# A change to a kernel

A Trainium2 kernel in Tile. Each change is traced through the code before it is run; then its result is given, and at the end why.

## The inputs

From the reference program:

~~~python
D_MODEL = 1024
BATCH = 1
SEQ = 1024
DEPTH = 1
HEAD_DIM = 64
N_HEADS_A = 4
N_HEADS_C = 4
N_HEADS_D = 4
CONV_CH = 4 * HEAD_DIM
CONV_K = 3
MIX_WIDTH = (N_HEADS_A + N_HEADS_C + N_HEADS_D) * HEAD_DIM + CONV_CH
N_GROUPS = MIX_WIDTH // HEAD_DIM
BLOCK = 128
CMP_LEN = 32
CMP_STRIDE = 16
CMP_HIDDEN = 256
SEL_BLOCK = 64
N_SELECT = 16
NSA_WINDOW = 512
N_NSA_BRANCH = 3
DILATED_CONFIGS = ((128, 1), (512, 4), (2048, 16))
D_FF = -(-(8 * D_MODEL) // (3 * 256)) * 256
A_COLS = N_HEADS_A * HEAD_DIM + 6 * HEAD_DIM + N_NSA_BRANCH * N_HEADS_A
IN_COLS = A_COLS + 3 * CONV_CH + 3 * N_HEADS_C * HEAD_DIM + 3 * N_HEADS_D * HEAD_DIM
NEG_INF = -1e30
FORCE_SCORE = 1e6
RMS_EPS = 1e-6
kernel_name = 'hybrid_nsa_conv_stickbreak_dilated'
_drawn_inputs = setup_inputs
def setup_inputs(seed: int = 0) -> dict:
    key = jax.random.key(seed)
    ks = jax.random.split(key, 23)
    L = DEPTH
    hd = HEAD_DIM
    def nrm(k, shape, scale):
        return jax.random.normal(k, shape, jnp.float32) * scale
    def gain(k, shape):
        return 1.0 + 0.02 * jax.random.normal(k, shape, jnp.float32)
    return {
        'x': nrm(ks[0], (BATCH, SEQ, D_MODEL), 1.0),
        'g_mix': gain(ks[1], (L, D_MODEL)),
        'w_in': nrm(ks[2], (L, D_MODEL, IN_COLS), D_MODEL ** -0.5),
        'b_gate': nrm(ks[3], (L, N_NSA_BRANCH * N_HEADS_A), 0.1),
        'g_q_nsa': gain(ks[4], (L, hd)),
        'g_k_cmp': gain(ks[5], (L, hd)),
        'g_k_slc': gain(ks[6], (L, hd)),
        'g_k_win': gain(ks[7], (L, hd)),
        'pe_k_cmp': nrm(ks[8], (L, CMP_LEN, hd), 0.1),
        'pe_v_cmp': nrm(ks[9], (L, CMP_LEN, hd), 0.1),
        'w1_k_cmp': nrm(ks[10], (L, CMP_LEN * hd, CMP_HIDDEN), (CMP_LEN * hd) ** -0.5),
        'w2_k_cmp': nrm(ks[11], (L, CMP_HIDDEN, hd), CMP_HIDDEN ** -0.5),
        'w1_v_cmp': nrm(ks[12], (L, CMP_LEN * hd, CMP_HIDDEN), (CMP_LEN * hd) ** -0.5),
        'w2_v_cmp': nrm(ks[13], (L, CMP_HIDDEN, hd), CMP_HIDDEN ** -0.5),
        'conv_w': nrm(ks[14], (L, CONV_K, CONV_CH), CONV_K ** -0.5),
        'g_q_dil': gain(ks[15], (L, hd)),
        'g_k_dil': gain(ks[16], (L, hd)),
        'g_out': gain(ks[17], (L, MIX_WIDTH)),
        'w_out': nrm(ks[18], (L, MIX_WIDTH, D_MODEL), MIX_WIDTH ** -0.5),
        'g_ffn': gain(ks[19], (L, D_MODEL)),
        'w_gate': nrm(ks[20], (L, D_MODEL, D_FF), D_MODEL ** -0.5),
        'w_up': nrm(ks[21], (L, D_MODEL, D_FF), D_MODEL ** -0.5),
        'w_down': nrm(ks[22], (L, D_FF, D_MODEL), D_FF ** -0.5),
    }
def setup_inputs(seed=0):
    import zlib
    import numpy as np
    out = dict(_drawn_inputs(seed))
    spreads = {}
    factors = {'b_gate': 2.952,
     'g_q_nsa': 8.0,
     'g_k_cmp': 8.0,
     'g_k_slc': 8.0,
     'g_k_win': 8.0,
     'pe_k_cmp': 6.846,
     'g_q_dil': 8.0,
     'g_k_dil': 7.491,
     'g_out': 3.803,
     'g_ffn': 5.057}
    for name, (base, spread) in spreads.items():
        noise = np.random.default_rng([zlib.crc32(name.encode()), seed]).standard_normal(out[name].shape)
        drawn = base * np.exp(spread * noise) if base else spread * noise
        out[name] = jnp.asarray(drawn.astype(out[name].dtype))
    for name, factor in factors.items():
        out[name] = (out[name] * factor).astype(out[name].dtype)
    return out
~~~

## The kernel

This version passes the check below. Parts that the changes do not touch are left out, as marked.

~~~python
import math
from contextlib import ExitStack
import concourse.bass as bass
import concourse.tile as tile
from concourse import mybir
from concourse._compat import with_exitstack
from concourse.masks import make_identity
F32 = mybir.dt.float32
F32R = mybir.dt.float32r
AF = mybir.ActivationFunctionType
OP = mybir.AluOpType
PSUM = bass.MemoryType.PSUM
DRAM = bass.MemoryType.DRAM
T = 1024
D = 1024
NT = T // 128
KT = D // 128
HD = 64
NF = 22
NBLK = 63
EPS = 1e-6
BIG = 1e30
GELU_C = 2.0 * math.sqrt(2.0 / math.pi)
@with_exitstack
def hybrid(ctx, tc, x, gmix, wa1, wa2, wkv, wcv, wd, wc, bgate, gcols, pe, w1, w2,
           convw, gout, wout, gffn, wgate, wup, wdown, c_wa, c_wsp, c_wd, c_wc, c_ind, out):
    nc = tc.nc
    cst = ctx.enter_context(tc.tile_pool(name="cst", bufs=1))
    xp_ = ExitStack()
    xp = xp_.enter_context(tc.tile_pool(name="xp", bufs=1, reuse_waits="tile"))
    wq_ = ExitStack()
    main = wq_.enter_context(tc.tile_pool(name="wp", bufs=1, side="right", reuse_waits="tile"))
    smq = wq_.enter_context(tc.tile_pool(name="smq", bufs=1, side="right", reuse_waits="tile"))
    pp_ = ExitStack()
    ppr = pp_.enter_context(tc.tile_pool(name="ppr", bufs=1, space=PSUM, reuse_waits="tile"))
    dram = ctx.enter_context(tc.tile_pool(name="dram", bufs=1, space=DRAM))
    mixd = dram.tile([8, 128, T], F32, name="mixd")
    nc.scalar.preload_act_table_set("natural_log_exp_and_others")
    ident = cst.tile([128, 128], F32, name="ident")
    make_identity(nc, ident)
    gcol = cst.tile([128, 6], F32, name="gcol")
    gsc = cst.tile([128, 6], F32, name="gsc")
    go = cst.tile([128, KT], F32, name="go")
    cvw = cst.tile([128, 2, 3], F32, name="cvw")
    pet = cst.tile([128, 2, 16], F32, name="pet")
    bgt = cst.tile([128, 12], F32, name="bgt")
    ind = cst.tile([128, 1], F32, name="ind")
    half = cst.tile([128, 16], F32, name="half")
    nc.vector.memset(half, -0.5)
    epst = cst.tile([128, 1], F32, name="epst")
    nc.vector.memset(epst, EPS)
    one1 = cst.tile([128, 1], F32, name="one1")
    nc.vector.memset(one1, 1.0)
    blk1 = cst.tile([128, 128], F32, name="blk1")
# ... lines 55 to 57 left out
    gates = cst.tile([128, NT, 12], F32, name="gates")
    wct = cst.tile([128, 4, 120], F32, name="wct")
    def rsq(dst, ss, n, inv):
        m = sm.tile([128, 16], F32, tag="rsqm", bufs=4, name="rsqm")
        nc.vector.tensor_scalar(m[:, :n], ss, inv, EPS, op0=OP.mult, op1=OP.add)
        nc.gpsimd.tensor_tensor(dst, m[:, :n], half[:, :n], op=OP.pow)
    def f(ap):
        return ap.bitcast(F32)
    def split(dst_hi, dst_lo, raw, eng=None):
        if eng is nc.gpsimd:
            nc.gpsimd.tensor_copy(dst_hi, raw)
        else:
            nc.scalar.activation(dst_hi, raw, AF.Copy)
        nc.gpsimd.tensor_tensor(dst_lo, raw, f(dst_hi), op=OP.subtract)
    WS = 536
    def whl(name):
        return main.tile([128, WS], F32R, tag="whl", bufs=12, name=name)
    def wraw():
        return main.tile([128, WS], F32, tag="raw", bufs=3, name="raw")
    def urgent(fn):
        def g(*a, **k):
            with tc.high_priority():
                return fn(*a, **k)
        return g
    def load_w(src, n, groups, eng=None):
        if isinstance(groups, int):
            groups = [(k, groups) for k in range(0, KT, groups)]
        res = {}
        for k0, kp in groups:
            m = kp * n
            raw = wraw()
            nc.sync.dma_start(raw[:, :m].rearrange("p (k n) -> p k n", n=n), src[:, k0:k0 + kp, :])
            hi, lo = whl("whi"), whl("wlo")
            split(hi[:, :m], lo[:, :m], raw[:, :m], eng)
            for k in range(kp):
                c = slice(k * n, (k + 1) * n)
                res[k0 + k] = (hi[:, c], lo[:, c])
        return res
    att = ExitStack()
    sm = att.enter_context(tc.tile_pool(name="sm", bufs=1, reuse_waits="tile"))
    pat = pp_.enter_context(tc.tile_pool(name="pat", bufs=1, space=PSUM, reuse_waits="tile"))
    def Stile():
        return smq.tile([128, 1024], F32, tag="QK", bufs=10, name="St")
    def S2(name="S"):
        return sm.tile([128, 512], F32, tag="S2", bufs=10, name=name)
    def Ttile():
        return pat.tile([128, 512], F32, tag="T", bufs=2, name="Tp")
    def SPt():
        return pat.tile([128, 512], F32, tag="SP", bufs=3, name="SPp")
    def Ot():
        return pat.tile([128, 512], F32, tag="O", bufs=1, name="Op")
    def PRt():
        return ppr.tile([128, 512], F32, tag="PR", bufs=2, name="PRp")
    XH = xp.tile([128, KT, T], F32R, tag="X", bufs=2, name="XH")
    XL = xp.tile([128, KT, T], F32R, tag="X", bufs=2, name="XL")
    def normed_rows(src, gbc, tmp):
        ss = sm_small.tile([128, 4], F32, tag="ss", bufs=4, name="ss")
        n = D // len(src)
        for i, s in enumerate(src):
            nc.scalar.activation(tmp[:, i * n:(i + 1) * n], s, AF.Square, accum_out=ss[:, i:i + 1])
        if len(src) == 2:
            nc.vector.tensor_tensor(ss[:, 0:1], ss[:, 0:1], ss[:, 1:2], op=OP.add)
        m = sm_small.tile([128, 2], F32, tag="ssm", bufs=4, name="ssm")
        nc.vector.tensor_scalar(m[:, 0:1], ss[:, 0:1], 1.0 / D, EPS, op0=OP.mult, op1=OP.add)
        nc.gpsimd.tensor_tensor(ss[:, 2:3], m[:, 0:1], half[:, 0:1], op=OP.pow)
        for i, s in enumerate(src):
            c = slice(i * n, (i + 1) * n)
            nc.vector.scalar_tensor_tensor(tmp[:, c], s, ss[:, 2:3], gbc[:, c], op0=OP.mult, op1=OP.mult)
    def norm_transpose(src, gbc, t, H, L, tmp, tpool):
        normed_rows([src], gbc, tmp)
        for j in range(2):
            tp = tpool()
            for i in range(4):
                k = 4 * j + i
                nc.tensor.transpose(tp[:, i * 128:(i + 1) * 128], tmp[:, k * 128:(k + 1) * 128], ident)
            tv = tp.rearrange("p (k n) -> p k n", n=128)
            hv = H[:, 4 * j:4 * j + 4, t * 128:(t + 1) * 128]
            nc.scalar.activation(hv, tv, AF.Copy)
            nc.vector.tensor_tensor(L[:, 4 * j:4 * j + 4, t * 128:(t + 1) * 128], tv, f(hv), op=OP.subtract)
    sm_small = cst
    xts = []
    gbc = smq.tile([128, T], F32, tag="QK", bufs=10, name="gbc")
    wA2 = {}
    wraws = []
    for t in range(NT):
        xt = smq.tile([128, T], F32, tag="QK", bufs=10, name="xt")
        nc.sync.dma_start(xt, x[t * 128:(t + 1) * 128, :])
        xts.append(xt)
        if t == 0:
            nc.sync.dma_start(gbc, bass.AP(tensor=gmix.tensor, offset=gmix.offset, ap=[[0, 128], [1, D]]))
        if t < 2:
            wr = sm.tile([128, 2 * T], F32, tag="V", bufs=2, name="wr")
            nc.sync.dma_start(wr[:, :4 * 268].rearrange("p (k n) -> p k n", n=268), wa2[:, 4 * t:4 * t + 4, :])
            wraws.append(wr)
    for dst, src in ((bgt, bgate), (gcol, gcols), (ind, c_ind)):
        nc.sync.dma_start(dst, src)
    nc.vector.tensor_copy(gsc, gcol)
    nc.vector.tensor_scalar(gsc[:, 0:1], gcol[:, 0:1], -1.0 / 8.0, None, op0=OP.mult)
    nc.vector.tensor_scalar(gsc[:, 4:5], gcol[:, 4:5], -1.0 / 8.0, None, op0=OP.mult)
    for k0 in range(0, KT, 2):
        hi, lo = whl("whi"), whl("wlo")
        split(hi, lo, wraws[k0 // 4][:, (k0 % 4) * 268:(k0 % 4 + 2) * 268])
        for k in range(2):
            c = slice(k * 268, (k + 1) * 268)
            wA2[k0 + k] = (hi[:, c], lo[:, c])
    wKV = {}
    for k0 in (0, 4):
        raw = S2("kvr")
        nc.sync.dma_start(raw.rearrange("p (k n) -> p k n", n=128), wkv[:, k0:k0 + 4, :])
        kvt = [sm.tile([128, 512], F32R, tag="S2", bufs=10, name="kv") for _ in range(2)]
        split(kvt[0], kvt[1], raw)
        for k in range(4):
            wKV[k0 + k] = tuple(z[:, k * 128:(k + 1) * 128] for z in kvt)
    for t in range(NT):
        tmp = sm.tile([128, T], F32, tag="W", bufs=2, name="xn")
        norm_transpose(xts[t], gbc, t, XH, XL, tmp, Ttile)
    def mm3(ps, a, b, first, last):
        nc.tensor.matmul(ps, a[0], b[0], start=first, stop=False)
        nc.tensor.matmul(ps, a[0], b[1], start=False, stop=False)
        nc.tensor.matmul(ps, a[1], b[0], start=False, stop=last)
    pend = []
    def tick(n=1):
        for e in list(pend):
            e[0] -= n
            if e[0] <= 0:
                pend.remove(e)
                e[1]()
    def proj_tok(w, n, evac):
        for t in range(NT):
            tick()
            ps = PRt()
            c = slice(t * 128, (t + 1) * 128)
            for k in range(KT):
                mm3(ps[:, :n], (XH[:, k, c], XL[:, k, c]), w[k], k == 0, k == KT - 1)
            with tc.high_priority():
                evac(t, ps)
    def proj_T(w, evac):
        for h in range(2):
            tick()
            ps = PRt()
            c = slice(h * 512, (h + 1) * 512)
            for k in range(KT):
                mm3(ps, w[k], (XH[:, k, c], XL[:, k, c]), k == 0, k == KT - 1)
            with tc.high_priority():
                evac(h, ps)
    def qktile(name):
        return (smq.tile([128, T], F32R, tag="QK", bufs=10, name=name + "h"),
                smq.tile([128, T], F32R, tag="QK", bufs=10, name=name + "l"))
    def vtile(name):
        return sm.tile([128, NT, 2, 128], F32R, tag="V", bufs=2, name=name)
    def v_evac(V, t, src):
        hv = V[:, t, :, 0:64]
        nc.scalar.activation(hv, src, AF.Copy)
        nc.vector.tensor_tensor(V[:, t, :, 64:128], src, f(hv), op=OP.subtract)
    def tk2(name):
        return sm.tile([128, 512], F32, tag="tk", bufs=4, name=name)
    def heads_norm(raw, nh, dst_view, src_view, r_view):
        sq = tk2("sq")
        nc.scalar.activation(sq[:, :nh * 64], raw, AF.Square)
        ss = sm.tile([128, 16], F32, tag="hss", bufs=4, name="hss")
        nc.vector.tensor_reduce(ss[:, :nh], sq[:, :nh * 64].rearrange("p (h d) -> p h d", d=64),
                                axis=mybir.AxisListType.X, op=OP.add)
        rsq(ss[:, 8:8 + nh], ss[:, :nh], nh, 1.0 / HD)
        nc.vector.tensor_tensor(dst_view, src_view, r_view(ss[:, 8:8 + nh]), op=OP.mult)
    @urgent
    def hi_lo(dst, c, src, sc):
        nc.scalar.activation(dst[0][:, c], src, AF.Copy, scale=sc)
        nc.vector.scalar_tensor_tensor(dst[1][:, c], src, sc, f(dst[0][:, c]), op0=OP.mult, op1=OP.subtract)
    class Pairs:
        def __init__(self, dests):
            self.dests = dests
            self.pend = []
        def add(self, t, tile_):
            self.pend.append((t, tile_))
            if len(self.pend) < 2:
                return
            grp, self.pend = self.pend, []
            pend.append([3, lambda: self.flush(grp)])
        def flush(self, grp):
            t0 = grp[0][0]
            for i, (dst, sc) in enumerate(self.dests):
                tp = PRt()
                for j in range(4):
                    s = grp[j // 2][1]
                    o = j % 2 * 256 + i * 128
                    nc.tensor.transpose(tp[:, j * 128:(j + 1) * 128], s[:, o:o + 128], ident)
                hi_lo(dst, slice(t0 * 128, (t0 + 4) * 128), tp, sc)
    def bc(ap, n):
        return ap[:, :, None].to_broadcast([128, ap.shape[1], n])
    def normed(pr):
        hold = {}
        def ev(t, ps):
            if t % 2 == 0:
                hold["raw"] = tk2("raw")
            raw = hold["raw"]
            c = slice(t % 2 * 256, t % 2 * 256 + 256)
            nc.scalar.activation(raw[:, c], ps[:, :256], AF.Copy)
            if t % 2:
                rv = raw.rearrange("p (h d) -> p h d", d=64)
                heads_norm(raw, 8, rv, rv, lambda r: bc(r, 64))
                pr.add(t - 1, raw)
        return ev
    def v_T(V):
        def ev(h, ps):
            raw = tk2("vraw")
            nc.scalar.activation(raw, ps, AF.Copy)
            tp = PRt()
            for j in range(4):
                nc.tensor.transpose(tp[:, j * 128:(j + 1) * 128], raw[:, j * 128:(j + 1) * 128], ident)
            tv = tp.rearrange("p (t h d) -> p t h d", h=2, d=64)
            hv = V[:, 4 * h:4 * h + 4, :, 0:64]
            nc.scalar.activation(hv, tv, AF.Copy)
            nc.vector.tensor_tensor(V[:, 4 * h:4 * h + 4, :, 64:128], tv, f(hv), op=OP.subtract)
        return ev
    load_u = urgent(load_w)
    def proj_dil(hp):
        Q, K, V = qktile("dq"), qktile("dk"), vtile("VD")
        proj_tok(load_u(wd[hp][:, :, 0:256], 256, 2), 256, normed(Pairs([(Q, gsc[:, 4:5]), (K, gsc[:, 5:6])])))
        proj_T(load_u(wd[hp][:, :, 256:384], 128, 4), v_T(V))
        return Q, K, V
    def proj_stick(hp):
        Q, K, V = qktile("cq"), qktile("ck"), vtile("VC")
        for i, (dst, sc) in enumerate(((Q, 0.125), (K, 1.0))):
            proj_T(load_u(wc[hp][:, :, 128 * i:128 * i + 128], 128, 4),
                   lambda h, ps: hi_lo(dst, slice(h * 512, (h + 1) * 512), ps, sc))
        proj_T(load_u(wc[hp][:, :, 256:384], 128, 4), v_T(V))
        return Q, K, V
    ks, kw = qktile("ks"), qktile("kw")
    q01, q23 = qktile("q01"), qktile("q23")
    VA = vtile("VA")
    prk = Pairs([(ks, gsc[:, 2:3]), (kw, gsc[:, 3:4])])
    kraw = {}
    def ev_a2(t, ps):
        if t % 2 == 0:
            kraw["r"] = tk2("rawk")
        raw = kraw["r"]
        nc.scalar.activation(raw[:, t % 2 * 128:t % 2 * 128 + 128], ps[:, :128], AF.Copy)
        v_evac(VA, t, ps[:, 128:256].rearrange("p (h d) -> p h d", d=64))
        g = sm.tile([128, 12], F32, tag="gt", bufs=2, name="gt")
# ... lines 297 to 311 left out
    for dst, src in ((pet, pe), (wct, c_wc), (go, gout), (cvw, convw)):
        nc.sync.dma_start(dst, src)
    KK, VV = Stile(), Stile()
    def ev_kv(h, ps):
        o = h * 512
        for r0, dst in ((0, KK), (64, VV)):
            src = ps[r0:r0 + 64, :]
            nc.scalar.activation(dst[0:64, o:o + 512], src, AF.Copy)
            if h == 0:
                nc.vector.tensor_copy(dst[64:128, 0:496], src[:, 16:512])
            else:
                nc.vector.tensor_copy(dst[64:128, 496:1008], src)
    proj_T(wKV, ev_kv)
    kcT = cst.tile([128, 64], F32, name="kcT")
    vcHL = cst.tile([64, 128], F32R, name="vcHL")
    for z, src in ((0, KK), (1, VV)):
        BL = Stile()
        bv = BL[:, :16 * 63].rearrange("p (l n) -> p l n", n=63)
        sv = bass.AP(tensor=src.tensor, offset=src.offset, ap=[src.ap[0], [1, 16], [16, 63]])
        nc.vector.tensor_tensor(bv, sv, pet[:, z, :, None].to_broadcast([128, 16, 63]), op=OP.add)
        ps = [SPt(), SPt()]
# ... lines 333 to 350 left out
        w2t = sm.tile([128, 512], F32, tag="S2", bufs=10, name="w2t")
# ... lines 352 to 356 left out
        if z == 0:
            kc = sm.tile([128, 512], F32, tag="S2", bufs=10, name="kc")
            ss = sm.tile([128, 16], F32, tag="hss", bufs=4, name="hss")
# ... lines 360 to 371 left out
    proj_tok(load_w(wa1, 256, 2), 256, normed(Pairs([(q01, gsc[:, 0:1]), (q23, gsc[:, 0:1])])))
    def qk_pair(Q, K, qt, c0, n):
        ps = [SPt(), SPt()]
        qc = slice(qt * 128, (qt + 1) * 128)
        kc_ = slice(c0, c0 + n)
        for i, (a, b) in enumerate(((0, 0), (0, 1), (1, 0))):
            for h in range(2):
                r = slice(h * 64, (h + 1) * 64)
                nc.tensor.matmul(ps[h][:, :n], Q[a][r, qc], K[b][r, kc_], start=i == 0, stop=i == 2)
        return ps
    def chunks(j0, L):
        res = []
        c = j0
        while c < L:
            w = min(512, L - c)
            res.append((c, w, max(256, w)))
            c += w
        return res
    def reduce_min(S, ps, W, mm, first):
        nc.vector.tensor_tensor_reduce(S, ps, W, op0=OP.add, op1=OP.min, scale=1.0,
                                       scalar=3e38 if first else mm, accum_out=mm)
    def evac_T(tp, ranges, zero=None):
        ph = sm.tile([128, 512], F32R, tag="pth", bufs=2, name="pth")
        pl = sm.tile([128, 512], F32R, tag="ptl", bufs=2, name="ptl")
        for rows, c0, c1 in ranges:
            nc.scalar.activation(ph[:rows, c0:c1], tp[:rows, c0:c1], AF.Copy)
            nc.vector.tensor_tensor(pl[:rows, c0:c1], tp[:rows, c0:c1], f(ph[:rows, c0:c1]), op=OP.subtract)
        if zero is not None:
            nc.gpsimd.memset(f(ph[:, zero:zero + 128]), 0.0)
            nc.gpsimd.memset(f(pl[:, zero:zero + 128]), 0.0)
        return ph, pl
    def pv(o, items, first=True, last=True):
        n = len(items)
        for g in range(0, n, 2):
# ... lines 406 to 425 left out
    def o_evac(o, writes):
        tmp = sm.tile([128, 256], F32, tag="otmp", bufs=2, name="otmp")
        nc.scalar.activation(tmp[64:128, :], o[64:128, :256], AF.Copy)
        for dst, c0, c1 in writes:
            nc.vector.tensor_tensor(dst, o[0:64, c0:c1], tmp[64:128, c0:c1], op=OP.add)
    def mixtile():
        return sm.tile([128, 256], F32, tag="MO", bufs=2, name="MO")
    def qtmp(name):
        return smq.tile([128, T], F32, tag="QK", bufs=10, name=name)
    stores = []
    def finish(k8, c0, n, m, tmp):
        nc.scalar.activation(tmp, m, AF.Square)
        for h in range(0, n, 512):
# ... lines 439 to 443 left out
        nc.scalar.activation(tmp, tmp, AF.Exp, scale=-0.5)
        nc.vector.tensor_tensor(m, m, tmp, op=OP.mult)
# ... lines 446 to 448 left out
    def flush_stores():
        while stores:
            nc.sync.dma_start(*stores.pop(0))
    def tk():
        return sm.tile([128, 256], F32, tag="otmp", bufs=2, name="tk")
    def attn_nsa(hp, Q):
        Wt = [sm.tile([128, T], F32, tag="W", bufs=2, name="W") for _ in range(2)]
        Wsp = [sm.tile([128, 128], F32, tag="Wsp", bufs=2, name="Wsp") for _ in range(2)]
# ... lines 457 to 459 left out
        for qt in range(NT):
            if qt % 2 == 0:
                MO = mixtile()
            L = 128 * (qt + 1)
# ... lines 464 to 481 left out
            def small():
                return (sm.tile([128, 2], F32, tag="mm", bufs=6, name="mm"),
                        sm.tile([128, 4], F32, tag="ll", bufs=6, name="ll"))
            def branch(b, K, chs, special, first):
                mm, ll = small()
                S = [[], []]
# ... lines 488 to 507 left out
            Sc = sm.tile([128, 2, 64], F32, tag="Sc", bufs=2, name="Sc")
# ... lines 509 to 512 left out
            for h in range(2):
                reduce_min(Sc[:, h, :63], ps[h][:, :63], wct[:, 2 * hp + h, 8 * (7 - qt):8 * (7 - qt) + 63],
                           mm[:, h:h + 1], True)
            norm(0, [[Sc[:, 0, :63]], [Sc[:, 1, :63]]], mm, ll)
            tp = Ttile()
            for h in range(2):
                nc.tensor.transpose(tp[:63, h * 128:(h + 1) * 128], Sc[:, h, :63], ident)
            ph, pl = evac_T(tp, [(63, 0, 256)])
            nc.tensor.matmul(o[:, :256], vcHL[:63, :], ph[:63, :256], start=True, stop=False)
            nc.tensor.matmul(o[:, :256], vcHL[:63, :], pl[:63, :256], start=False, stop=False)
            pv(o, branch(1, ks, chunks(0, L), False, False), first=False, last=False)
            wch = chunks(0, L) if qt < 4 else [(j0, 384, 384), (j0 + 384, 256, 256)]
            pv(o, branch(2, kw, wch, qt >= 4, False), first=False)
            mv = MO[:, qt % 2 * 128:qt % 2 * 128 + 128]
            o_evac(o, [(mv[h * 64:(h + 1) * 64, :], h * 128, (h + 1) * 128) for h in range(2)])
            if qt % 2:
                finish(hp, qt * 128 - 128, 256, MO, tk())
    def pv_heads(P, V, qp, k8):
        MO = mixtile()
        for h in range(2):
            o = Ot()
            items = []
            for k in range(2 * qp + 2):
                ci, c = k // 4, slice((k % 4) * 128, (k % 4 + 1) * 128)
                items.append((P[h, 0, ci][:, c] if k <= 2 * qp else None, P[h, 1, ci][:, c], V[:, k, h, :]))
            pv(o, items)
            o_evac(o, [(MO[h * 64:(h + 1) * 64, :], 0, 256)])
        finish(k8, qp * 256, 256, MO, tk())
    def attn_dil(hp, Q, K, V):
        Wt = [sm.tile([128, T], F32, tag="W", bufs=2, name="W") for _ in range(2)]
        for h in range(2):
            nc.sync.dma_start(Wt[h], c_wd[2 * hp + h])
        for qp in range(NT // 2):
            P = {}
            mm = sm.tile([128, 4], F32, tag="mm", bufs=6, name="mm")
            ll = sm.tile([128, 8], F32, tag="ll", bufs=6, name="ll")
            two = qp >= 2
            for j in range(2):
                qt = 2 * qp + j
                L = 128 * (qt + 1)
                w0 = 128 * (7 - qt)
                chs = chunks(0, L)
                for ci, (c0, w, n) in enumerate(chs):
                    ps = qk_pair(Q, K, qt, c0, n)
                    for h in range(2):
                        P[h, j, ci] = S2()
                        reduce_min(P[h, j, ci][:, :w], ps[h][:, :w], Wt[h][:, w0 + c0:w0 + c0 + w],
                                   mm[:, 2 * h + j:2 * h + j + 1], ci == 0)
                for h in range(2):
                    i = 2 * h + j
                    for ci, (c0, w, n) in enumerate(chs):
                        S = P[h, j, ci][:, :w]
# ... lines 565 to 569 left out
            for h in range(2):
                for j in range(2):
                    for ci, (c0, w, n) in enumerate(chunks(0, 128 * (2 * qp + j + 1))):
                        S = P[h, j, ci][:, :w]
                        nc.vector.tensor_scalar(S, S, ll[:, 2 * h + j:2 * h + j + 1], None, op0=OP.mult)
            pv_heads(P, V, qp, 6 + hp)
    def attn_stick(hp, Q, K, V):
        for qp in range(NT // 2):
            P = {}
            car = {}
            for ci in range(qp // 2, -1, -1):
                for j in range(2):
                    qt = 2 * qp + j
                    c0 = ci * 512
                    w = min(512, 128 * (qt + 1) - c0)
                    diag = ci == qp // 2
                    ps = qk_pair(Q, K, qt, c0, max(256, w))
                    for h in range(2):
                        z = ps[h][:, :w]
                        S = P[h, j, ci] = S2()
                        S = S[:, :w]
# ... lines 591 to 594 left out
                        if diag:
                            nc.gpsimd.affine_select(S[:, w - 128:w], S[:, w - 128:w], pattern=[[-1, 128]],
                                                    compare_op=OP.is_gt, fill=0.0, base=0, channel_multiplier=1)
                        R = S2("R")
                        nc.vector.tensor_tensor_scan(R[:, :w][:, ::-1], one1.to_broadcast([128, w]), S[:, ::-1],
                                                     initial=0.0 if diag else car[h, j],
                                                     op0=OP.mult, op1=OP.add)
                        if ci:
                            car[h, j] = sm.tile([128, 1], F32, tag="car", bufs=8, name="car")
                            nc.gpsimd.tensor_copy(car[h, j], R[:, 0:1])
                        nc.vector.tensor_tensor(S, z, R[:, :w], op=OP.subtract)
                        if diag:
                            nc.gpsimd.affine_select(S[:, w - 128:w], S[:, w - 128:w], pattern=[[-1, 128]],
                                                    compare_op=OP.is_gt, fill=-BIG, base=0, channel_multiplier=1)
                        nc.scalar.activation(S, S, AF.Exp)
            pv_heads(P, V, qp, 4 + hp)
    def conv(i):
        y, cu = qtmp("cy"), qtmp("cu")
        hs = [slice(h * 512, (h + 1) * 512) for h in range(2)]
        w = load_u(wcv[3 * i], 128, 4)
        proj_T(w, lambda h, ps: nc.scalar.activation(y[:, hs[h]], ps, AF.Copy))
        w = load_u(wcv[3 * i + 1], 128, 4)
        proj_T(w, lambda h, ps: nc.vector.tensor_tensor(cu[:, hs[h]], ps, y[:, hs[h]], op=OP.mult))
        nc.scalar.activation(y, cu, AF.Copy, scale=cvw[:, i, 2:3])
        for s in (1, 2):
            nc.vector.scalar_tensor_tensor(y[:, s:], cu[:, :T - s], cvw[:, i, 2 - s:3 - s], y[:, s:],
                                           op0=OP.mult, op1=OP.add)
        w = load_u(wcv[3 * i + 2], 128, 4)
        proj_T(w, lambda h, ps: nc.vector.tensor_tensor(y[:, hs[h]], ps, y[:, hs[h]], op=OP.mult))
        finish(2 + i, 0, T, y, cu)
    def gained(k, dst, tile_, c=slice(0, T)):
        nc.sync.dma_start(tile_, mixd[k][:, c])
        nc.scalar.activation(dst[0], tile_, AF.Copy, scale=go[:, k:k + 1])
        nc.vector.scalar_tensor_tensor(dst[1], tile_, go[:, k:k + 1], f(dst[0]), op0=OP.mult, op1=OP.subtract)
    tick(9)
    attn_nsa(0, q01)
    attn_nsa(1, q23)
    for i in range(2):
        conv(i)
    qkv = proj_dil(0)
    tick(9)
    attn_dil(0, *qkv)
    qkv = proj_dil(1)
    tick(9)
    attn_dil(1, *qkv)
    qkv = proj_stick(0)
    tick(9)
    attn_stick(0, *qkv)
    qkv = proj_stick(1)
    tick(9)
    attn_stick(1, *qkv)
    flush_stores()
    MH = xp.tile([128, KT, T], F32R, tag="X", bufs=2, name="MH")
    ML = xp.tile([128, KT, T], F32R, tag="X", bufs=2, name="ML")
    for k in (0, 1, 2, 3, 6, 7, 4):
        gained(k, (MH[:, k, :], ML[:, k, :]), qtmp("gm"))
    X2 = []
    for h in range(2):
        for p in range(NT // 2):
            v = qtmp("x2").rearrange("p (a n) -> p a n", a=2)
            src = x[p * 256:(p + 1) * 256, h * 512:(h + 1) * 512]
            nc.sync.dma_start(v, src.rearrange("(a p) n -> p a n", p=128))
            X2.append(v)
    def x2(t, h):
        return X2[h * (NT // 2) + t // 2][:, t % 2, :]
    CH = ((0, 256), (256, 256), (512, 256), (768, 256))
    def out_stage(c0, n, ks_, groups, mh, ml, eng):
        w = load_u(wout[:, :, c0:c0 + n], n, groups, eng)
        for t in range(NT):
            ps = PRt()
            c = slice(t * 128, (t + 1) * 128)
            for k in ks_:
                mm3(ps[:, :n], (mh(k)[:, c], ml(k)[:, c]), w[k], k == ks_[0], k == ks_[-1])
            xv = x2(t, c0 // 512)[:, c0 % 512:c0 % 512 + n]
            nc.vector.tensor_tensor(xv, ps[:, :n], xv, op=OP.add)
    for c0, n in CH:
        out_stage(c0, n, (0, 1, 2, 3, 6, 7, 4), ((0, 2), (2, 2), (6, 2), (4, 1)),
                  lambda k: MH[:, k, :], lambda k: ML[:, k, :], nc.gpsimd)
    M5 = qktile("M5")
    for h in range(2):
        c = slice(h * 512, (h + 1) * 512)
        gained(5, (M5[0][:, c], M5[1][:, c]), wraw()[:, :512], c)
    w5 = []
    for h in range(2):
        raw = wraw()
        nc.sync.dma_start(raw[:, :512], wout[:, 5, h * 512:(h + 1) * 512])
        hi, lo = whl("whi"), whl("wlo")
        split(hi[:, :512], lo[:, :512], raw[:, :512])
        w5.append((hi[:, :512], lo[:, :512]))
    att.close()
    xp_.close()
    x2d = [[dram.tile([128, 512], F32, name=f"x2d{t}{h}") for h in range(2)] for t in range(NT)]
    hd = [[dram.tile([128, 512], F32, name=f"hd{k}{h}") for h in range(2)] for k in range(NF)]
    bp_ = ExitStack()
    bp = bp_.enter_context(tc.tile_pool(name="bp", bufs=1, reuse_waits="tile"))
    lp_ = ExitStack()
    lp = lp_.enter_context(tc.tile_pool(name="lp", bufs=1, reuse_waits="tile"))
    BN = ("B11", "B21", "B22", "T1", "T2", "T3", "T4")
    BO = {n: tuple(bp.tile([128, 4, 512], F32R, name=n + p) for p in "hl") for n in BN}
    gfb = lp.tile([128, T], F32, name="gfb")
    nc.sync.dma_start(gfb, bass.AP(tensor=gffn.tensor, offset=gffn.offset, ap=[[0, 128], [1, D]]))
    def ln2(t):
        c = slice(t * 128, (t + 1) * 128)
        for h in range(2):
            ps = PRt()
            o = slice(h * 512, (h + 1) * 512)
            mm3(ps, (M5[0][:, c], M5[1][:, c]), w5[h], True, True)
            nc.vector.tensor_tensor(x2(t, h), ps, x2(t, h), op=OP.add)
            nc.sync.dma_start(x2d[t][h], x2(t, h))
        tmp = lp.tile([128, T], F32, tag="nt", bufs=2, name="nt")
        normed_rows([x2(t, 0), x2(t, 1)], gfb, tmp)
        res = []
        for j in range(2):
            tp = SPt() if j else Ttile()
            for i in range(4):
                k = 4 * j + i
                nc.tensor.transpose(tp[:, i * 128:(i + 1) * 128], tmp[:, k * 128:(k + 1) * 128], ident)
            res.append(tp)
        return res
    for t in range(4):
        c = slice(t * 128, (t + 1) * 128)
        def put(name, src, eng):
            hi, lo = (z[:, :, c] for z in BO[name])
            sv = src.rearrange("p (k n) -> p k n", n=128)
            nc.scalar.activation(hi, sv, AF.Copy)
            eng.tensor_tensor(lo, sv, f(hi), op=OP.subtract)
        def diff(a, b):
            d = lp.tile([128, 512], F32, tag="df", bufs=3, name="df")
            nc.vector.tensor_tensor(d, a, b, op=OP.subtract)
            return d
        b11, b21 = ln2(t)
        put("B11", b11, nc.vector)
        put("B21", b21, nc.vector)
        b12, b22 = ln2(t + 4)
        c12 = lp.tile([128, 512], F32, tag="df", bufs=3, name="c12")
        nc.scalar.activation(c12, b12, AF.Copy)
        t1 = diff(c12, b11)
        put("T1", t1, nc.gpsimd)
        t3 = diff(b22, c12)
        put("T3", t3, nc.gpsimd)
        t2 = diff(b22, t1)
        put("B22", b22, nc.vector)
        put("T2", t2, nc.gpsimd)
        t4 = diff(b21, t2)
        put("T4", t4, nc.gpsimd)
    lp_.close()
    wq_.close()
    pp_.close()
    fwp = ctx.enter_context(tc.tile_pool(name="fwp", bufs=1, side="right", reuse_waits="tile"))
    f1_ = ExitStack()
    f1 = f1_.enter_context(tc.tile_pool(name="f1", bufs=1, side="right", reuse_waits="tile"))
    pf = ctx.enter_context(tc.tile_pool(name="pf", bufs=1, space=PSUM, reuse_waits="tile"))
    def PF():
        return pf.tile([128, 512], F32, tag="pf", bufs=8, name="pf")
    def fraw():
        return fwp.tile([128, T], F32, tag="fraw", bufs=4, name="fraw")
    def fw(i):
        return fwp.tile([128, 2, 512], F32R, tag="ab"[i], bufs=5 - i, name="fw")
    nfw = [0]
    def tmp1(name):
        return f1.tile([128, 512], F32, tag="f1t", bufs=12, name=name)
    def add(eng, d, a, b, op=OP.add):
        eng.tensor_tensor(d, a, b, op=op)
        return d
    def winograd(src, i):
        raw = []
        for j in range(2):
            r = fraw()
            nc.sync.dma_start(r, src[2 * i + j])
            raw.append(r)
        a11, a12, a21, a22 = raw[0][:, :512], raw[0][:, 512:], raw[1][:, :512], raw[1][:, 512:]
        def part(a, eng):
            nfw[0] += 1
            wt = fw(nfw[0] % 2)
            nc.scalar.activation(wt[:, 0, :], a, AF.Copy)
            eng.tensor_tensor(wt[:, 1, :], a, f(wt[:, 0, :]), op=OP.subtract)
            return wt
        def ssum(a, b, op):
            return add(nc.vector, f1.tile([128, 512], F32, tag="fs", bufs=5, name="fs"), a, b, op)
        def prod(wt, bname):
            ps = PF()
            bh, bl = BO[bname]
            for k in range(4):
                c = slice(k * 128, (k + 1) * 128)
                nc.tensor.matmul(ps, wt[:, 0, c], bh[:, k, :], start=k == 0, stop=False)
                nc.tensor.matmul(ps, wt[:, 0, c], bl[:, k, :], start=False, stop=False)
                nc.tensor.matmul(ps, wt[:, 1, c], bh[:, k, :], start=False, stop=k == 3)
            return ps
        p = prod(part(a11, nc.gpsimd), "B11")
        p1 = tmp1("p1")
        nc.scalar.activation(p1, p, AF.Copy)
        s1 = ssum(a21, a22, OP.add)
        s2 = ssum(s1, a11, OP.subtract)
        u2 = add(nc.vector, tmp1("u2"), prod(part(s2, nc.vector), "T2"), p1)
        p = prod(part(s1, nc.vector), "T1")
        p5 = tmp1("p5")
        nc.scalar.activation(p5, p, AF.Copy)
        add(nc.vector, p1, prod(part(a12, nc.gpsimd), "B21"), p1)
        s3 = ssum(a11, a21, OP.subtract)
        u3 = add(nc.vector, tmp1("u3"), prod(part(s3, nc.vector), "T3"), u2)
        s4 = ssum(a12, s2, OP.subtract)
        add(nc.vector, u2, prod(part(s4, nc.vector), "B22"), u2)
        add(nc.gpsimd, u2, u2, p5)
        add(nc.gpsimd, p5, u3, p5)
        add(nc.vector, u3, prod(part(a22, nc.gpsimd), "T4"), u3)
        return p1, u2, u3, p5
    for i in range(NF // 2):
        g = winograd(wgate, i)
        sg = []
        for c in g:
            nc.scalar.activation(c, c, AF.Silu)
            sg.append(c)
        u = winograd(wup, i)
        for j in range(4):
            add(nc.vector, sg[j], u[j], sg[j], OP.mult)
            (nc.gpsimd if i == NF // 2 - 1 else nc.sync).dma_start(hd[2 * i + j // 2][j % 2], sg[j])
    f1_.close()
    bp_.close()
    f2 = ctx.enter_context(tc.tile_pool(name="f2", bufs=1, reuse_waits="tile"))
    def part2(raw, k, i, eng):
        if k < 4:
            wt = fw(i)
        else:
            wt = f2.tile([128, 2, 512], F32R, tag="hw"[i], bufs=NF - 4, name="hw")
        nc.scalar.activation(wt[:, 0, :], raw, AF.Copy)
        eng.tensor_tensor(wt[:, 1, :], raw, f(wt[:, 0, :]), op=OP.subtract)
        return wt
    def fetch(n, k):
        th, dh = PASSES[n]
        raw = fraw()
        if n % 2 == 0:
            nc.sync.dma_start(raw[:, :512], hd[k][th])
        if n != 2:
            nc.sync.dma_start(raw[:, 512:], wdown[k, :, dh * 512:(dh + 1) * 512])
        if n % 2 == 0:
            hs[k] = part2(raw[:, :512], k, 0, nc.vector)
        if n != 2:
            ws[k] = part2(raw[:, 512:], k, 1, nc.vector if n + k // 4 == 0 else nc.gpsimd)
    hs, ws = {}, {}
    PASSES = ((0, 0), (0, 1), (1, 1), (1, 0))
    with tc.high_priority():
        for k in range(4):
            fetch(0, k)
    for n, (th, dh) in enumerate(PASSES):
        o = slice(dh * 512, (dh + 1) * 512)
        ps = [PF() for _ in range(4)]
        def step(k, t):
            c = slice(t * 128, (t + 1) * 128)
            mm3(ps[t], (hs[k][:, 0, c], hs[k][:, 1, c]), (ws[k][:, 0, :], ws[k][:, 1, :]), k == 0, k == NF - 1)
        for k in range(NF):
            if n + k // 4:
# ... lines 846 to 849 left out
        for t in range(4):
            for k in range(NF - 4, NF):
                step(k, t)
            r = f2.tile([128, 512], F32, tag="x2", bufs=3, name="x2r")
            nc.sync.dma_start(r, x2d[4 * th + t][dh])
            nc.vector.tensor_tensor(r, ps[t], r, op=OP.add)
            nc.sync.dma_start(out[(4 * th + t) * 128:(4 * th + t + 1) * 128, o], r)
def _layout(i):
    import numpy as np
    f32 = np.float32
    w = np.asarray(i["w_in"])[0]
    widths = [256, 64, 64, 64, 64, 64, 64, 12, 256, 256, 256, 256, 256, 256, 256, 256, 256]
    names = "qa kca vca ksa vsa kwa vwa g cb cc cu qc kc vc qd kd vd".split()
    off = dict(zip(names, np.cumsum([0] + widths[:-1])))
    wid = dict(zip(names, widths))
    def cols(*parts):
        idx = np.concatenate([np.arange(off[p[0]] + (p[1] if len(p) > 1 else 0),
                                        off[p[0]] + (p[2] if len(p) > 1 else wid[p[0]])) for p in parts])
        return np.ascontiguousarray(w[:, idx].reshape(8, 128, len(idx)).transpose(1, 0, 2))
    d = {}
# ... lines 870 to 878 left out
    two = lambda n: np.tile(np.asarray(i[n])[0], 2)
    d["gcols"] = np.stack([two(n) for n in ("g_q_nsa", "g_k_cmp", "g_k_slc", "g_k_win", "g_q_dil", "g_k_dil")], 1)
    def pe2(n):
        p = np.asarray(i[n])[0]
        return np.concatenate([p[:16].T, p[16:].T], 0)
    d["pe"] = np.stack([pe2("pe_k_cmp"), pe2("pe_v_cmp")], 1)
    def w1l(n):
        a = np.asarray(i[n])[0].reshape(32, 64, 256)
        return np.concatenate([a[:16].transpose(1, 0, 2), a[16:].transpose(1, 0, 2)], 0)
# ... lines 888 to 903 left out
    mult = (dist <= 128) * 1 + ((dist % 4 == 0) & (dist <= 512)) * 1 + (dist % 16 == 0) * 1
# ... lines 905 to 911 left out
_INS = ["x", "gmix", "wa1", "wa2", "wkv", "wcv", "wd", "wc", "bgate", "gcols", "pe", "w1", "w2", "convw", "gout",
        "wout", "gffn", "wgate", "wup", "wdown", "c_wa", "c_wsp", "c_wd", "c_wc", "c_ind"]
def kernel(**inputs):
# ... lines 915 to 923 left out
    for n in _INS:
        a = d[n]
        arrays[f"in_{n}_dram"] = a
        args.append(nc.dram_tensor(f"in_{n}_dram", a.shape, _mybir.dt.from_np(a.dtype), kind="ExternalInput").ap())
    args.append(nc.dram_tensor("out_0_dram", (T, D), _mybir.dt.float32, kind="ExternalOutput").ap())
# ... lines 929 to 933 left out
~~~

## The check

Each version is built for the chip and then run in the instruction-level simulator with its race detector on. The run must end, and the outputs must be finite and agree with the reference within bounds. A version can fail by a data race, a semaphore race, a deadlock, NaN or inf, wrong values, a read of memory that it has not written, or a refusal by the build. The simulator fills memory that was never written with NaN and refuses most reads of bytes that still belong to an earlier tile. Tile gives a tile its slot at its first write; tiles of one tag take their slots in the order in which the code first writes them, while other ready work may be reordered; a deadlock over slots is found when the kernel is built. The race detector takes semaphore waits and drains, with what follows from them, as order. Queue order serves between TensorE's matmuls and transposes, except in the row-tile case below; on another engine it does not order a compute instruction's write after an earlier compute instruction's read, whatever the distance. It also counts as data races, when nothing orders them, two engines on one PSUM bank and 32-partition quadrant, reads included; two matmuls from different row tiles of one tiling mode into one bank and quadrant; and two Pool instructions in which different Q7 cores both read or both write the same 16 partitions, the cores being counted from each operand's start partition. A wait on an engine's compute instruction covers its earlier compute instructions. Most reads of SBUF or PSUM bytes last written under another tensor's name are refused, padding included.

## Change 1, to the kernel above

~~~diff
--- before.py
+++ after.py
@@ -110,7 +110,7 @@
         return ppr.tile([128, 512], F32, tag="PR", bufs=2, name="PRp")
     XH = xp.tile([128, KT, T], F32R, tag="X", bufs=2, name="XH")
     XL = xp.tile([128, KT, T], F32R, tag="X", bufs=2, name="XL")
-    def normed_rows(src, gbc, tmp):
+    def normed_rows(src, gbc, tmp, dst=None):
         ss = sm_small.tile([128, 4], F32, tag="ss", bufs=4, name="ss")
         n = D // len(src)
         for i, s in enumerate(src):
@@ -122,7 +122,8 @@
         nc.gpsimd.tensor_tensor(ss[:, 2:3], m[:, 0:1], half[:, 0:1], op=OP.pow)
         for i, s in enumerate(src):
             c = slice(i * n, (i + 1) * n)
-            nc.vector.scalar_tensor_tensor(tmp[:, c], s, ss[:, 2:3], gbc[:, c], op0=OP.mult, op1=OP.mult)
+            d = dst[i] if dst else tmp[:, c]
+            nc.vector.scalar_tensor_tensor(d, s, ss[:, 2:3], gbc[:, c], op0=OP.mult, op1=OP.mult)
     def norm_transpose(src, gbc, t, H, L, tmp, tpool):
         normed_rows([src], gbc, tmp)
         for j in range(2):
@@ -648,39 +649,51 @@
     ML = xp.tile([128, KT, T], F32R, tag="X", bufs=2, name="ML")
     for k in (0, 1, 2, 3, 6, 7, 4):
         gained(k, (MH[:, k, :], ML[:, k, :]), qtmp("gm"))
-    X2 = []
-    for h in range(2):
-        for p in range(NT // 2):
-            v = qtmp("x2").rearrange("p (a n) -> p a n", a=2)
-            src = x[p * 256:(p + 1) * 256, h * 512:(h + 1) * 512]
-            nc.sync.dma_start(v, src.rearrange("(a p) n -> p a n", p=128))
-            X2.append(v)
+    X2 = {}
+    def load_x2(h, p):
+        v = qtmp("x2").rearrange("p (a n) -> p a n", a=2)
+        src = x[p * 256:(p + 1) * 256, h * 512:(h + 1) * 512]
+        nc.sync.dma_start(v, src.rearrange("(a p) n -> p a n", p=128))
+        X2[h, p] = v
     def x2(t, h):
-        return X2[h * (NT // 2) + t // 2][:, t % 2, :]
-    CH = ((0, 256), (256, 256), (512, 256), (768, 256))
-    def out_stage(c0, n, ks_, groups, mh, ml, eng):
-        w = load_u(wout[:, :, c0:c0 + n], n, groups, eng)
-        for t in range(NT):
+        return X2[h, t // 2][:, t % 2, :]
+    def out_mm(w, c0, n, ks_, ts):
+        for t in ts:
             ps = PRt()
             c = slice(t * 128, (t + 1) * 128)
             for k in ks_:
-                mm3(ps[:, :n], (mh(k)[:, c], ml(k)[:, c]), w[k], k == ks_[0], k == ks_[-1])
+                mm3(ps[:, :n], (MH[:, k, c], ML[:, k, c]), w[k], k == ks_[0], k == ks_[-1])
             xv = x2(t, c0 // 512)[:, c0 % 512:c0 % 512 + n]
             nc.vector.tensor_tensor(xv, ps[:, :n], xv, op=OP.add)
-    for c0, n in CH:
-        out_stage(c0, n, (0, 1, 2, 3, 6, 7, 4), ((0, 2), (2, 2), (6, 2), (4, 1)),
-                  lambda k: MH[:, k, :], lambda k: ML[:, k, :], nc.gpsimd)
-    M5 = qktile("M5")
+    for q in range(4):
+        load_x2(0, q)
+    early = (0, 1, 2, 3, 6, 7, 4)
+    for c0 in (0, 256):
+        w = load_w(wout[:, :, c0:c0 + 256], 256, ((0, 2), (2, 2), (6, 2), (4, 1)), nc.gpsimd)
+        out_mm(w, c0, 256, early, range(NT))
+    late = (0, 1, 2, 3, 4, 6, 7, 5)
+    w2_ = load_w(wout[:, :, 512:768], 256, 2, nc.gpsimd)
+    w3_ = load_w(wout[:, :, 768:1024], 256, ((0, 2), (2, 2)), nc.gpsimd)
+    wv = sm.tile([128, 4, 512], F32R, tag="V", bufs=2, name="wv")
+    for i, k0 in enumerate((4, 6)):
+        raw = wraw()
+        nc.sync.dma_start(raw[:, :512].rearrange("p (k n) -> p k n", n=256), wout[:, k0:k0 + 2, 768:1024])
+        split(wv[:, 2 * i, :], wv[:, 2 * i + 1, :], raw[:, :512], nc.gpsimd)
+        for k in range(2):
+            w3_[k0 + k] = tuple(wv[:, 2 * i + j, k * 256:(k + 1) * 256] for j in range(2))
+    raw = wraw()
+    nc.sync.dma_start(raw[:, :512], wout[:, 5, 0:512])
+    w5 = (whl("whi")[:, :512], whl("wlo")[:, :512])
+    split(w5[0], w5[1], raw[:, :512], nc.gpsimd)
     for h in range(2):
         c = slice(h * 512, (h + 1) * 512)
-        gained(5, (M5[0][:, c], M5[1][:, c]), wraw()[:, :512], c)
-    w5 = []
-    for h in range(2):
-        raw = wraw()
-        nc.sync.dma_start(raw[:, :512], wout[:, 5, h * 512:(h + 1) * 512])
-        hi, lo = whl("whi"), whl("wlo")
-        split(hi[:, :512], lo[:, :512], raw[:, :512])
-        w5.append((hi[:, :512], lo[:, :512]))
+        gained(5, (MH[:, 5, c], ML[:, 5, c]), wraw()[:, :512], c)
+        ts = range(4 * h, 4 * h + 4)
+        out_mm({5: w5}, 0, 512, (5,), ts)
+        for q in range(2):
+            load_x2(1, 2 * h + q)
+        out_mm(w2_, 512, 256, late, ts)
+        out_mm(w3_, 768, 256, late, ts)
     att.close()
     xp_.close()
     x2d = [[dram.tile([128, 512], F32, name=f"x2d{t}{h}") for h in range(2)] for t in range(NT)]
@@ -689,54 +702,54 @@
     bp = bp_.enter_context(tc.tile_pool(name="bp", bufs=1, reuse_waits="tile"))
     lp_ = ExitStack()
     lp = lp_.enter_context(tc.tile_pool(name="lp", bufs=1, reuse_waits="tile"))
-    BN = ("B11", "B21", "B22", "T1", "T2", "T3", "T4")
+    BN = ("B22", "T1", "T2", "T3", "T4", "B11", "B21")
     BO = {n: tuple(bp.tile([128, 4, 512], F32R, name=n + p) for p in "hl") for n in BN}
     gfb = lp.tile([128, T], F32, name="gfb")
     nc.sync.dma_start(gfb, bass.AP(tensor=gffn.tensor, offset=gffn.offset, ap=[[0, 128], [1, D]]))
     def ln2(t):
-        c = slice(t * 128, (t + 1) * 128)
+        xs = [x2(t, 0), x2(t, 1)]
         for h in range(2):
-            ps = PRt()
-            o = slice(h * 512, (h + 1) * 512)
-            mm3(ps, (M5[0][:, c], M5[1][:, c]), w5[h], True, True)
-            nc.vector.tensor_tensor(x2(t, h), ps, x2(t, h), op=OP.add)
-            nc.sync.dma_start(x2d[t][h], x2(t, h))
-        tmp = lp.tile([128, T], F32, tag="nt", bufs=2, name="nt")
-        normed_rows([x2(t, 0), x2(t, 1)], gfb, tmp)
+            nc.sync.dma_start(x2d[t][h], xs[h])
+        normed_rows(xs, gfb, lp.tile([128, T], F32, tag="nt", bufs=2, name="nt"), xs)
+    def rows(t):
         res = []
         for j in range(2):
             tp = SPt() if j else Ttile()
             for i in range(4):
-                k = 4 * j + i
-                nc.tensor.transpose(tp[:, i * 128:(i + 1) * 128], tmp[:, k * 128:(k + 1) * 128], ident)
+                nc.tensor.transpose(tp[:, i * 128:(i + 1) * 128], x2(t, j)[:, i * 128:(i + 1) * 128], ident)
             res.append(tp)
         return res
+    def put(name, src, eng, t):
+        c = slice(t % 4 * 128, t % 4 * 128 + 128)
+        hi, lo = (z[:, :, c] for z in BO[name])
+        sv = src.rearrange("p (k n) -> p k n", n=128)
+        nc.scalar.activation(hi, sv, AF.Copy)
+        eng.tensor_tensor(lo, sv, f(hi), op=OP.subtract)
+    def diff(a, b):
+        d = lp.tile([128, 512], F32, tag="df", bufs=3, name="df")
+        nc.vector.tensor_tensor(d, a, b, op=OP.subtract)
+        return d
+    with tc.high_priority():
+        for t in range(4):
+            ln2(t)
+            b11, b21 = rows(t)
+            put("B11", b11, nc.vector, t)
+            put("B21", b21, nc.vector, t)
     for t in range(4):
-        c = slice(t * 128, (t + 1) * 128)
-        def put(name, src, eng):
-            hi, lo = (z[:, :, c] for z in BO[name])
-            sv = src.rearrange("p (k n) -> p k n", n=128)
-            nc.scalar.activation(hi, sv, AF.Copy)
-            eng.tensor_tensor(lo, sv, f(hi), op=OP.subtract)
-        def diff(a, b):
-            d = lp.tile([128, 512], F32, tag="df", bufs=3, name="df")
-            nc.vector.tensor_tensor(d, a, b, op=OP.subtract)
-            return d
-        b11, b21 = ln2(t)
-        put("B11", b11, nc.vector)
-        put("B21", b21, nc.vector)
-        b12, b22 = ln2(t + 4)
+        ln2(t + 4)
+        b12, b22 = rows(t + 4)
         c12 = lp.tile([128, 512], F32, tag="df", bufs=3, name="c12")
         nc.scalar.activation(c12, b12, AF.Copy)
+        b11, b21 = rows(t)
         t1 = diff(c12, b11)
-        put("T1", t1, nc.gpsimd)
+        put("T1", t1, nc.gpsimd, t)
         t3 = diff(b22, c12)
-        put("T3", t3, nc.gpsimd)
+        put("T3", t3, nc.gpsimd, t)
         t2 = diff(b22, t1)
-        put("B22", b22, nc.vector)
-        put("T2", t2, nc.gpsimd)
+        put("B22", b22, nc.vector, t)
+        put("T2", t2, nc.gpsimd, t)
         t4 = diff(b21, t2)
-        put("T4", t4, nc.gpsimd)
+        put("T4", t4, nc.gpsimd, t)
     lp_.close()
     wq_.close()
     pp_.close()
~~~

### Trace

1. Hunks in order.
   - `normed_rows` gains `dst=None`, so the scaled rows may go to `dst[i]` instead of `tmp[:, c]`.
   - The output projection is rewritten. `X2` becomes a dict filled by `load_x2` (tag QK, 10 slots). `out_mm` takes a list of row tiles. `load_w` replaces `load_u`.
   - All weights of columns 512 to 1023 are loaded ahead as `w2_`, `w3_` and `wv` (tags whl with 12 slots, raw with 3, V with 2).
   - `M5` disappears, and k = 5 goes into `MH[:, 5, c]` and `ML[:, 5, c]`. `w5` is now one hi/lo pair of tag whl.
   - In the feed-forward preparation, `BN` is reordered, `ln2` normalises in place in the x2 tiles, and `rows` makes the transposes (tags T and SP). `put` and `diff` move out of the loop, and the first four row tiles run under high priority.

2. `normed_rows` with `dst`. The call is `normed_rows(xs, gfb, lp.tile(...), xs)`. For n = 512 and two sources, both Square activations read the sources into `tmp`. Then `scalar_tensor_tensor(d, s, ss[:, 2:3], gbc[:, c], ...)` has d equal to s. Is the raw row still needed afterwards? It is stored first by `nc.sync.dma_start(x2d[t][h], xs[h])`, and Tile orders the later write after that DMA's read of the same bytes. An exactly coinciding in-place write is elementwise. The old `norm_transpose` call passes no `dst` and is unchanged.

3. QK slots. The seven `gm` tiles are temporary. `load_x2(0, q)` takes four, and `load_x2(1, 2 * h + q)` takes two in each trip, eight in all. With 10 slots and no `M5`, there is room. Is every key present before it is read? `x2(t, 0)` for t = 0..7 reads (0,0) to (0,3), loaded up front. `x2(t, 1)` at h = 0 has t = 0..3 and needs (1,0), (1,1); at h = 1 it needs (1,2), (1,3). Each pair is loaded just before use.

4. MH rows. `early` leaves out 5, so nothing reads `MH[:, 5, :]` before `gained(5, ...)`. For h = 0, columns 0..511 are written, and `ts` = 0..3 reads columns 0..511. For h = 1, columns 512..1023 are matched by `ts` = 4..7. Every read is covered.

5. `wv` contents and the V slots. Trip i = 0 holds k = 4, 5 with hi in `wv[:, 0, :]` and lo in `wv[:, 1, :]`; trip i = 1 holds k = 6, 7 in planes 2 and 3. `w3_[k0 + k]` picks `k * 256` inside each plane, matching the raw layout. The size is 4 * 512 = 2048 floats, equal to the other V tiles (8 * 2 * 128). Two slots exist, and the last attention's V releases one of them. The indexing is sound.

6. Tag whl, 12 slots, run by hand. `load_w` writes `hi, lo = whl("whi"), whl("wlo")` for each group.
   - c0 = 0: groups (0,2), (2,2), (6,2), (4,1), so 8 tiles, numbers 1 to 8.
   - c0 = 256: 8 more, numbers 9 to 16. Numbers 13 to 16 wait for the first set, whose readers are the c0 = 0 matmuls. Those precede them and do not depend on them.
   - `w2_`: `groups` is the integer 2, giving (0,2), (2,2), (4,2), (6,2), so 8 tiles, numbers 17 to 24. They take slots freed by earlier sets.
   - `w3_`: two groups, 4 tiles, numbers 25 to 28.
   - `w5 = (whl("whi")[:, :512], whl("wlo")[:, :512])`: numbers 29 and 30.

   Once the c0 = 256 matmuls are done, numbers 17 to 28 are exactly 12 tiles and fill every slot.

7. Can any of numbers 17 to 28 be released before number 29 is written? Their readers are `out_mm(w2_, 512, 256, late, ts)` and `out_mm(w3_, 768, 256, late, ts)`, both inside `for h in range(2)`. `late` = (0,1,2,3,4,6,7,5) names all eight k, so every tile of `w2_` and all four of `w3_` are read at h = 0 and again at h = 1. A slot returns only after the last accessor, which is an h = 1 matmul.

8. Could those h = 1 matmuls run ahead of the `w5` matmuls, if the scheduler reorders? Each `out_mm` trip takes `ps = PRt()`, tag PR with 2 slots, and first writes it with its first matmul. In code order the first PR tiles of the h loop are the four of `out_mm({5: w5}, 0, 512, (5,), ts)` at h = 0. The matmuls of `w2_` write later PR tiles. Tiles of one tag are first written in the code's order, so no `w2_` matmul may open its PR tile before the `w5` matmuls have opened theirs. The `w5` matmul reads `w5[0]`, written by `split(w5[0], w5[1], ...)`, whose first write needs a whl slot.

   The ring is therefore: `w5` split, waiting for a slot held by `w2_` or `w3_`; that slot, waiting for h = 1 matmuls; those matmuls, waiting behind the h = 0 `w5` PR tiles; those tiles, waiting for the `w5` split. It closes regardless of priority.

9. Is the count off by some tile that shares or never takes a slot? `wv` uses tag V, so the k = 4..7 half of `w3_` is already excluded from the twelve. `{5: w5}` holds slices of two new whl tiles, both of which are written. The live need is 8 + 4 + 2 = 14 against `bufs=12`. In the former code, `out_stage` consumed its 8 tiles before the last 4 `w5` tiles were read in `ln2`, so at most the rotating set was held. No line printed returns a slot in time.

10. Tag raw, 3 slots. Each raw tile is read by its split and freed. The split of the `w5` raw tile would also hang behind the same slots, which is a consequence of the ring rather than a second cause.

11. The later region, briefly. `rows(t)` takes one T and one SP tile. In the second loop `b12, b22` then `b11, b21` need two T and two SP tiles, within 2 and 3. The next trip's `b12` waits for the current `c12` copy, which does not depend on it. Tag `df` with 3 slots sees c12, t1, t3, t2, t4: t2 waits for c12, last read by the `t3` diff; t4 waits for t1, last read by the `t2` diff and the T1 `put`. Both precede. GpSimd puts take SBUF sources only (t1, t3, t2, t4 are `lp` tiles), and PSUM sources go through `nc.vector`, consistent with the Trainium skill's PSUM page, which says GpSimd has no PSUM access. Each vector `tensor_tensor` here has at most one PSUM input: `diff(b22, c12)` pairs PSUM with SBUF, and c12 is the copy that makes `diff(c12, b11)` legal.

12. Space: pool tags and tile sizes are unchanged, `bp` holds the same seven pairs, and `wv` reuses V. No growth arises there.

13. Weighing. Only the whl tag fails, and it fails on every schedule, because the slot ring of step 8 does not depend on timing. It would be found while the kernel is built, before any values exist. No other fault was found to precede it. The forecast is a deadlock over the whl slots at the first write of the `w5` tiles.

Verdict before the run: it deadlocks (chance of passing: 4 in 100).

### Result

The version deadlocked.

~~~text
DeadlockException: Deadlock detected!
Tile whi_8309 (needed by I-8311, InstTensorCopy from kernel.py::68) is waiting for a slot of tag 'whl' of pool 'wp' (bufs=12); all of that tag's slots are held by whi_8264, whi_8270, whi_8276, whi_8282, whi_8288, whi_8294, wlo_8265, wlo_8271, wlo_8277, wlo_8283, wlo_8289, wlo_8295.
If the tiles on a line above must be live at the same time, raise bufs= for their tag or give some of them another tag.
  line 942, in kernel: with _tile.TileContext(nc) as tc:
~~~

## Trying a fix

Steps 6 to 9 found it: `whi_8309` is the hi tile of `w5`, number 29, and the twelve listed holders are the eight tiles of `w2_` and four of `w3_`, which last until h = 1. A repair must keep `w5` out of `whl`; tag `S2`, idle after attention, fits its 512 columns.

~~~diff
--- before.py
+++ after.py
@@ -684,5 +684,5 @@
     raw = wraw()
     nc.sync.dma_start(raw[:, :512], wout[:, 5, 0:512])
-    w5 = (whl("whi")[:, :512], whl("wlo")[:, :512])
+    w5 = tuple(sm.tile([128, 512], F32R, tag="S2", bufs=10, name="w5")[:, :512] for _ in range(2))
     split(w5[0], w5[1], raw[:, :512], nc.gpsimd)
     for h in range(2):
~~~

The `whl` need falls to 8 + 4 = 12 of 12, and no later tile asks for that tag. The two `w5` tiles take `S2` slots that attention has left, with the same size and dtype as the `kv` tiles, so space does not grow. Their last reads precede `att.close()` in the code; `bp` tiles over those bytes must wait for them. A second fault in the reordered feed-forward preparation is the main risk, and the hand count finds none. Chance of passing: 85 in 100.

The patched version passed the check.

The run confirms that moving `w5` out of `whl` clears the deadlock, and that the rest of the change passes the check; the patched version was not run on a chip. It cures the fault and keeps the loading ahead. It gives up some freedom: `bp` tiles placed over the `w5` bytes must wait for the last `w5` matmul. The try says that a repair must keep `w5` out of `whl`; that is too strong. `bufs=14` for `whl` would also give the `w5` pair its slots, if the space allows it; that was not run.

## Why change 1 failed

The rule comes from the slot order: a slot returns only after its holder's last access, and tiles of one tag are first written in code order. A wait for a slot can therefore end only where at least one holder can reach its last access without anything that stands behind the waiting tile's first write. Here the last accesses of all twelve holders stand behind it. Before the change, each `out_stage` read its 8 weight tiles in matmuls that came before anything of `w5`, so slots always came back.

On a chip. The build stops while the instructions are being ordered, so no program exists and nothing reaches a chip.

The trace in hindsight. Steps 6 to 8 decided it and hold: the count fills the tag, `late` reads every holder in both trips of h, and the `PR` order puts the `w5` matmuls first. Step 9's count of 14 against 12 holds too. None of these steps rested on left-out lines. The patched version, which differs only in where `w5` lives, passes, so the check finds no fault in what steps 2 to 5, 11 and 12 examined: in-place normalising, x2 slots, `wv` planes, `df` slots and space. Step 10 is wrong in one detail: the two raw tiles of `gained(5, ...)` have no split, and are read by the `activation` and the `scalar_tensor_tensor` in `gained`. They too are freed after those reads, so the forecast does not change.

To carry over. When weights are loaded ahead and held across a loop, count the tiles of their tag that must be live together against `bufs`. If the tag is full, check whether the next tile of that tag feeds work that must come before the last access of every holder, through data or, as here, through the order in which the tiles of another tag are first written.
